# A change to a kernel

A Trainium2 kernel in raw Bass. Each change is traced through the code before it is run; then its result is given, and at the end why.

## The inputs

From the reference program:

~~~python
D_MODEL = 1024
BATCH = 1
SEQ = 512
DEPTH = 1
HEAD_DIM = 64
FOX_HEADS = 8
NSA_HEADS = 8
NSA_KV_HEADS = 2
CMP_BLOCK = 32
CMP_STRIDE = 16
CMP_HIDDEN = 256
SLC_BLOCK = 64
SLC_TOPK = 16
WINDOW = 512
Q_BLOCK = 128
N_GROUPS = 4
EXPERTS_PER_GROUP = 4
N_EXPERTS = N_GROUPS * EXPERTS_PER_GROUP
TOP_K_IN_GROUP = 2
D_EXPERT = 512
RMS_EPS = 1e-6
NEG_INF = -1e30
FORCE_SCORE = 1e4
FOX_W = FOX_HEADS * HEAD_DIM
NSA_W = NSA_HEADS * HEAD_DIM
NSA_KV_W = NSA_KV_HEADS * HEAD_DIM
IN_COLS = (FOX_W, FOX_W, FOX_W, FOX_HEADS,
           NSA_W, NSA_KV_W, NSA_KV_W, NSA_KV_W, NSA_KV_W, NSA_KV_W, NSA_KV_W, 3 * NSA_HEADS,
           D_MODEL, D_MODEL)
D_IN = sum(IN_COLS)
A_HEADS = 8
A_HEAD_DIM = 64
A_WIDTH = A_HEADS * A_HEAD_DIM
DECAY_LORA = 64
ICLR_LORA = 64
DECAY_SCALE = 0.6065306597
GN_EPS = 64e-5
B_HEADS = 8
QK_NOPE_DIM = 64
QK_ROPE_DIM = 32
V_HEAD_DIM = 64
Q_LORA_RANK = 256
KV_LORA_RANK = 128
B_WIDTH = B_HEADS * V_HEAD_DIM
ROPE_THETA = 10000.0
NORM_EPS = 1e-6
def setup_inputs(seed=0):
    out = dict(first_inputs(seed))
    for name, value in second_inputs(seed + 1).items():
        if name != "x":
            out[name + "_2"] = value
    return out
def setup_inputs(seed=0):
    import zlib
    import numpy as np
    out = dict(_drawn_inputs(seed))
    spreads = {}
    factors = {'fox_q_g': 6.794,
     'fox_k_g': 3.632,
     'nsa_q_g': 7.496,
     'nsa_k_g': 5.155,
     'b_router': 8.0,
     'b_gate_2': 23.002,
     'k_k_2': 47.704,
     'gn_bias_2': 57.281,
     'g_q_2': 8.0,
     'g_kv_2': 6.847,
     'w0_2': 3.307,
     'w_decay_up_2': 5.807,
     'w_iclr_up_2': 2.775,
     'k_a_2': 8.0,
     'gn_gain_2': 8.0}
    for name, (base, spread) in spreads.items():
        noise = np.random.default_rng([zlib.crc32(name.encode()), seed]).standard_normal(out[name].shape)
        drawn = base * np.exp(spread * noise) if base else spread * noise
        out[name] = __import__('jax').numpy.asarray(drawn.astype(out[name].dtype))
    for name, factor in factors.items():
        out[name] = (out[name] * factor).astype(out[name].dtype)
    return out
~~~

## The kernel

This version passes the check below. Parts that the changes do not touch are left out, as marked.

~~~python
from contextlib import ExitStack
import numpy as np
import concourse.bass as bass
from concourse import mybir
F32 = mybir.dt.float32
BF16 = mybir.dt.bfloat16
U32 = mybir.dt.uint32
I32 = mybir.dt.int32
ALU = mybir.AluOpType
ACT = mybir.ActivationFunctionType
AX = mybir.AxisListType
EPS = 1e-6
# ... lines 13 to 16 left out
def constants():
    p = np.arange(128)
    parts, off = [], {}
# ... lines 20 to 52 left out
class Eng:
    def __init__(self, eng, own):
        self.eng, self.own, self.n, self.seen = eng, own, 0, {}
    def wait_ge(self, sem, n):
        if self.seen.get(sem.name, 0) < n:
            self.eng.wait_ge(sem, n)
            self.seen[sem.name] = n
    def after(self):
# ... lines 61 to 69 left out
class Psum:
    def __init__(self, banks, rings, full, empty):
        self.banks, self.rings, self.sfull, self.sfree = banks, rings, full, empty
        self.at = {r: 0 for r in rings}
        self.uses = [0] * len(banks)
        self.table = {}
# ... lines 76 to 78 left out
        assert key not in self.table, key
# ... lines 80 to 84 left out
    def ap(self, key):
        return self.banks[self.table[key][0]]
    def full(self, key):
        return self.sfull[self.table[key][0]]
    def free(self, key):
        return self.sfree[self.table[key][0]]
    def filled(self, key):
        b, u = self.table[key]
        return self.sfull[b], u
    def drained(self, key):
        b, u = self.table[key]
        return self.sfree[b], u
class Weights:
    def __init__(self, slots, sems):
        self.slots, self.sems, self.count = slots, sems, [0] * len(slots)
        self.table, self.before, self.held, self.ends, self.n = {}, {}, {}, {}, 0
    def plan(self, name, k, cols, loads=1, ring=(0, 1, 2)):
        s = ring[self.n % len(ring)]
        self.n += 1
        self.count[s] += 16 * loads
        self.before[name], self.held[s] = self.held.get(s), name
        v = self.slots[s][:, 0:k * cols].rearrange("p (k n) -> p k n", n=cols)
        self.table[name] = (s, v, self.count[s])
    def ap(self, name):
        return self.table[name][1]
    def sem(self, name):
        return self.sems[self.table[name][0]]
    def loaded(self, name):
        return self.sem(name), self.table[name][2]
    def last(self, name, key):
        self.ends[name] = key
    def old(self, name):
        return self.ends[self.before[name]] if self.before[name] else None
class Hand:
    def __init__(self, sem):
        self.sem, self.n = sem, 0
# ... lines 121 to 123 left out
def weave(first, second, every=1):
# ... lines 125 to 138 left out
def pipe(items, *stages):
    for _ in steps(items, *stages):
        pass
def after_steps(n, g):
    for _ in range(n):
        yield 1
    yield from g
class Place:
    def __init__(self, t, n, at=0):
        self.t, self.n, self.at = t, n, at
# ... lines 149 to 162 left out
def flat(ap):
    return ap.rearrange("p a b -> p (a b)")
def wcols(w, c0, n, rows=1024):
    return w[0:rows, c0:c0 + n].rearrange("(k p) n -> p k n", p=128)
def build(nc, a, coff, out, xs_dram, ys_dram):
    with ExitStack() as ctx:
        sem = lambda name: ctx.enter_context(nc.semaphore(name))
        pt, vt, st, gt = nc.tensor, nc.vector, nc.scalar, nc.gpsimd
        pe = Eng(nc.tensor, sem("tensor_own"))
        ve = Eng(nc.vector, sem("vector_own"))
        ac = Eng(nc.scalar, sem("scalar_own"))
        po = Eng(nc.gpsimd, sem("gpsimd_own"))
        sy = Eng(nc.sync, sem("sync_own"))
        ncst = sum(v[1] for v in coff.values())
        sb = lambda name, shape, dt=F32: ctx.enter_context(nc.sbuf_tensor(name, shape, dt))
# ... lines 178 to 183 left out
        X = sb("X", [128, 4, 1024])
        HT = sb("HT", [128, 8, 512])
        NW = 3
        CAP, OV = 96, 10
# ... lines 188 to 193 left out
        SM = sb("SM", [128, 1024])
        ARN = 29050
        AR = sb("AR", [128, ARN])
        banks = [ctx.enter_context(nc.psum_tensor(f"pb{i}", [128, 512], F32))[:, :] for i in range(8)]
        P = Psum(banks, {"S": (0, 1, 2), "T": (3, 4, 5), "O": (6, 7)},
                 [sem(f"bank{i}_full") for i in range(8)], [sem(f"bank{i}_free") for i in range(8)])
        s_x = [sem(f"x{t}_loaded") for t in range(4)]
        s_const = sem("constants_loaded")
        s_rows = [sem(f"rows{i}_loaded") for i in range(2)]
# ... lines 203 to 219 left out
        s_bar = sem("stage_ends")
        s_x2 = sem("key_windows_copied")
        s_z = sem("zeros_written")
        s_win = sem("windows_ready")
        s_cmin = sem("compressed_scores_shifted")
# ... lines 225 to 230 stand in the diff
        s_slot = sem("slots_ready")
        s_oneh = sem("one_hots_ready")
        s_gath = [sem(f"tokens{i}_gathered") for i in range(3)]
# ... lines 234 to 268 left out
        s_mid = sem("middle_decays_ready")
        s_bg = [sem(f"gate_bias{i}_loaded") for i in range(2)]
# ... lines 271 to 280 left out
        s_out2 = sem("branch_rows_ready")
        s_added = sem("expert_rows_added")
        s_mix2 = sem("mixed_rows2_ready")
# ... lines 284 to 290 stand in the diff
        ALLT = range(4)
        mm = pt.matmul
        bar = {"n": 0}
        part = {}
        def barrier(e):
            e.eng.drain().then_inc(s_bar, 1)
            part[e.own.name] = part.get(e.own.name, 0) + 1
            e.wait_ge(s_bar, 4 * part[e.own.name])
# ... lines 299 to 307 left out
        def rstd_ac(m, y):
            ac.wait_ge(*mean_h.nxt())
            ac.chain(lambda: st.activation(y, m, ACT.Ln))
# ... lines 311 to 317 stand in the diff
        W.plan("nsa_c", 8, 256)
# ... lines 319 to 334 stand in the diff
                W.plan(("eu", step), 8, 512, 1, ering)
            if step > 0:
                W.plan(("ed", step - 1), 4, 1024, 1, ering)
        W.n = 0
        W.plan("latent", 8, 416)
        W.plan("uq", 2, 768)
        W.plan("ukv", 1, 1024)
        W.plan("z_b", 8, 512)
        W.plan("wa", 8, 128)
        W.plan("lora", 1, 512, 2)
        for name in ("rk", "rr", "rv", "z_a"):
            W.plan(name, 8, 512)
        for c in range(2):
            W.plan(("gate2", c, 1), 8, 512)
            W.plan(("up2", c, 1), 4, 512)
        for c in range(2):
            W.plan(("gate2", c, 0), 8, 512)
        W.plan("up2a", 4, 1024)
        W.plan(("w_o", 0), 8, 512)
        W.plan(("w_o", 1), 8, 512)
        def proj_pe(key, ring, lT, t, nk, w, c0, n):
            s = P.take(pe, ring, key)
            for k in range(nk):
                r = mm(s[:, 0:n], lT[:, k, t * 128:(t + 1) * 128], w[:, k, c0:c0 + n], start=k == 0, stop=k == nk - 1)
            r.then_inc(P.full(key), 1)
# ... lines 360 to 371 left out
        def start_sy():
            for t in ALLT:
                nc.sync.dma_start(X[:, t, :], a["x"][0, t * 128:(t + 1) * 128, :]).then_inc(s_x[t], 16)
# ... lines 375 to 377 left out
            nc.sync.dma_start(v[:, :, 0:8], wcols(w, 1536, 8)).then_inc(W.sem("gates"), 16)
            nc.sync.dma_start(v[:, :, 8:32], wcols(w, 2824, 24)).then_inc(W.sem("gates"), 16)
            sy.wait_ge(s_rowz, 1)
# ... lines 381 to 386 left out
        def start_po():
            po.wait_ge(s_rowz, 1)
# ... lines 389 to 398 left out
            gt.dma_start(ys_dram[OROW:2944, :].rearrange("(b p) d -> p b d", p=128),
                         AR[:, 22016:23040].unsqueeze(1).to_broadcast([128, 11, 1024])).then_inc(s_yz, 16)
            po.wait_ge(s_const, 16)
# ... lines 402 to 416 left out
            pe.wait_ge(*P.drained("columns"))
        def start_ac():
            both_tables()
# ... lines 420 to 429 stand in the diff
                c = slice(t, t + 1)
                st.activation(self.junk, X[:, t, :], ACT.Square, accum_out=self.ss[:, c]).then_inc(s_square, 1)
                rstd_ac(self.m[:, c], self.y[:, c])
            def scale_ve(self, t, stored=None):
# ... lines 434 to 436 left out
                if t > 1:
                    ve.wait_ge(*P.filled(("norm", self.tag, t - 2, 1)))
                    if stored is not None:
                        ve.wait_ge(stored, 16 * (t // 2))
                ve.after()
                vt.tensor_scalar(self.buf[:, t % 2, :], X[:, t, :], self.rs[:, c], None, ALU.mult).then_inc(s_xn, 1)
            def turn_pe(self, t):
# ... lines 444 to 449 left out
                    r.then_inc(P.full(("norm", self.tag, t, g)), 1)
            def turn_ve(self, t):
# ... lines 452 to 458 stand in the diff
            def turned(self, t, e):
                e.wait_ge(*P.drained(("norm", self.tag, t, 0)))
                e.wait_ge(*P.drained(("norm", self.tag, t, 1)))
        class HeadTurn:
            def __init__(self, scr, nh):
                self.sq = [scr.take(nh * 64) for _ in range(2)]
                self.u = [scr.take(512) for _ in range(2)]
                self.nh, self.twice = nh, 8 // nh
                self.sm = [small.take(nh) for _ in range(4)]
                self.na = self.nv = self.np = 0
# ... lines 469 to 472 left out
            def norm_ve(self, src, free, s, turned):
# ... lines 474 to 477 left out
                ve.chain(lambda: vt.reduce_sum(ss, q.rearrange("p (h d) -> p h d", d=64), AX.X))
                ve.after()
                rstd_ve(rs, ss, 64, m, y, s)
                if turned is not None:
                    ve.wait_ge(*P.filled(turned))
# ... lines 483 to 494 left out
            def turn_pe(self, tag):
                u = self.u[self.np % 2]
                self.np += 1
                turn4_pe(("turn", *tag), u, 4)
            def turn_ac(self, tag, dst, t, gcol):
                key = ("turn", *tag)
                ac.wait_ge(*P.filled(key))
                st.activation(dst[:, :, t * 128:(t + 1) * 128], P.ap(key).rearrange("p (h q) -> p h q", q=128),
                              ACT.Copy, scale=PT[:, gcol:gcol + 1]).then_inc(P.free(key), 1)
# ... lines 504 to 507 left out
        class AttendPairs:
            tags = ("fox", "slc", "win")
            def __init__(self, scr, place):
                self.sc = [scr.take(2, 512) for _ in range(3)]
                self.pT = [scr.take(2, 512) for _ in range(2)]
                self.R = scr.take(512)
                self.nm = {i: place.take(8) for i in order_i}
                self.rs = {i: place.take(8) for i in order_i}
                self.ri = [place.take(8) for _ in range(2)]
# ... lines 517 to 520 left out
            def steps_pe(self, tag, qT, kT, V):
                def score(x):
# ... lines 523 to 528 left out
                    for hp in range(2):
                        mm(s[hp][:, L - 128:L], identb[:, :], causb[:, :], start=False, stop=True,
                           skip_group_check=True).then_inc(P.full(("s", tag, n, hp)), 1)
                def turn(x):
# ... lines 533 to 562 left out
            def steps_ve(self, tag, bias, gate, fin):
# ... lines 564 to 572 left out
                def turn(x):
                    L, n = (x["i"] + 1) * 128, x["n"]
                    ve.wait_ge(*P.filled(("t", tag, n, 0)))
                    vt.tensor_copy(self.pT[n % 2][:, 0, 0:L], P.ap(("t", tag, n, 0))[:, 0:L]).then_inc(
                        P.free(("t", tag, n, 0)), 1)
# ... lines 578 to 594 left out
            def steps_ac(self, tag):
# ... lines 596 to 607 left out
                def turn(x):
                    L, n = (x["i"] + 1) * 128, x["n"]
                    ac.wait_ge(*P.filled(("t", tag, n, 1)))
                    st.copy(self.pT[n % 2][:, 1, 0:L], P.ap(("t", tag, n, 1))[:, 0:L]).then_inc(
                        P.free(("t", tag, n, 1)), 1)
# ... lines 613 to 625 left out
        class Attend:
            def __init__(self, scr, place):
                self.p = [scr.take(512) for _ in range(3)]
                self.pT = [scr.take(512) for _ in range(3)]
                self.nm = {i: place.take(8) for i in order_i}
                self.rs = {i: place.take(8) for i in order_i}
            def steps_pe(self, tag, qT, kT, V, kd):
                def score(x):
# ... lines 634 to 637 left out
                    mm(s[:, L - 128:L], nidentb[:, :], causb[:, :], start=False, stop=True,
                       skip_group_check=True).then_inc(P.full(("s", tag, n)), 1)
                def turn(x):
                    i, n = x["i"], x["n"]
                    pe.wait_ge(*P.drained(("s", tag, n)))
                    s = P.take(pe, "T", ("t", tag, n))
                    for j in range(i + 1):
                        r = pt.transpose(s[:, j * 128:(j + 1) * 128], self.p[n % 3][:, j * 128:(j + 1) * 128], ident)
                    r.then_inc(P.full(("t", tag, n)), 1)
# ... lines 647 to 656 left out
            def steps_ve(self, tag, before, fin):
# ... lines 658 to 665 left out
                def turn(x):
                    i, n = x["i"], x["n"]
                    L = (i + 1) * 128
                    ve.wait_ge(*P.filled(("t", tag, n)))
                    vt.tensor_copy(self.pT[n % 3][:, 0:L], P.ap(("t", tag, n))[:, 0:L]).then_inc(
                        P.free(("t", tag, n)), 1)
# ... lines 672 to 688 left out
        def divide_ve(dst, key, rs, ri, gate=None):
# ... lines 690 to 698 left out
        def turn4_pe(key, src, n, ring="T"):
            s = P.take(pe, ring, key)
            for j in range(n):
                r = pt.transpose(s[:, j * 128:(j + 1) * 128], src[:, j * 128:(j + 1) * 128], ident)
            r.then_inc(P.full(key), 1)
        def turn4_ac(key, dst, t, n):
            ac.wait_ge(*P.filled(key))
            st.activation(dst[:, 0:n, t * 128:(t + 1) * 128], P.ap(key)[:, 0:n * 128].rearrange(
                "p (k q) -> p k q", q=128), ACT.Copy).then_inc(P.free(key), 1)
        w1 = a["w_in"][0]
        ar = Place(AR, ARN)
        foT = ar.take(4, 512)
        noT = ar.take(4, 512)
        base1 = ar.at
# ... lines 713 to 716 left out
        scr = Place(AR, ARN, ar.at)
# ... lines 718 to 734 left out
        def norm1_ac():
            def scale(t):
                ac.wait_ge(s_x[t], 16)
                norm1.scale_ac(t)
            pipe(ALLT, scale, None, None, lambda t: fox_v_ac(t) if t < 2 else None)
        def norm1_ve():
            def scale(t):
                ve.wait_ge(s_x[t], 16)
                norm1.scale_ve(t)
# ... lines 744 to 786 left out
        def heads_pe(name, tag, n0):
# ... lines 788 to 790 left out
            def turn(t):
                pe.wait_ge(*P.drained((name, t)))
                ht8.turn_pe((tag, t))
# ... lines 794 to 800 left out
        def heads_ve(name, tag, before, s):
            for t in ALLT:
                turned = ("turn", tag, t - 2) if t > 1 else (("turn", before, t + 2) if before else None)
# ... lines 804 to 869 left out
        def nsa_pe():
# ... lines 871 to 874 left out
            def turn(t):
                pe.wait_ge(s_head, t + 1)
                ht4.turn_pe(("nkv", t))
# ... lines 878 to 1033 left out
        def cmp_ve():
# ... lines 1035 to 1066 left out
            for i in ALLT:
# ... lines 1068 to 1081 left out
                vt.tensor_tensor(pv, pv, bc(nm8, 32), ALU.subtract).then_inc(s_cmin, 1)
# ... lines 1083 to 1092 left out
                vt.tensor_copy(flat(pcT[i % 2]), P.ap(("ct", i))[:, 0:256]).then_inc(P.free(("ct", i)), 1)
# ... lines 1094 to 1102 left out
        def local_fin(j):
            def fin(i, key, R):
# ... lines 1105 to 1110 left out
                ve.after()
# ... lines 1112 to 1117 left out
        def local_pe():
            for t in ALLT:
                for tag in ("nq", "nkv"):
                    pe.wait_ge(*P.drained(("turn", tag, t)))
            for j, tag in enumerate(("slc", "win")):
                yield from att.steps_pe(tag, lambda p: nq[:, p, :], lambda p: kT2[:, 2 * j + p // 2, :],
                                        lambda p, hp, jt: vT2[:, jt, j * 128 + (p // 2) * 64:j * 128 + (p // 2) * 64 + 64])
        def local_ve():
            ve.wait_ge(s_nb, 32)
            for j, tag in enumerate(("slc", "win")):
                gate = lambda i: gates[:, i, :].rearrange("p (h c) -> p h c", c=3)[:, :, 1 + j]
                yield from att.steps_ve(tag, bias, gate, local_fin(j))
# ... lines 1130 to 1209 stand in the diff
            def logits(t):
# ... lines 1211 to 1231 stand in the diff
                if t > 1:
                    ve.wait_ge(*P.filled(("lg", t - 2)))
                vt.tensor_copy(lgp[t % 2], P.ap(("lgp", t))[:, 0:128]).then_inc(P.free(("lgp", t)), 1)
            def logits(t):
# ... lines 1236 to 1243 stand in the diff
        m1, m2, m3 = small.take(4), small.take(4), small.take(4)
        g1, gx = small.take(4, 4), small.take(4, 4)
        oh = small.take(4, 4)
# ... lines 1247 to 1252 left out
        p1, p2, ps_ = small.take(4), small.take(4), small.take(4)
# ... lines 1254 to 1262 left out
        op_ = Place(AR, ARN, 26456)
# ... lines 1264 to 1277 left out
        def route_ve():
# ... lines 1279 to 1286 left out
            vt.tensor_tensor(g1, gl, bc(m1, 4), ALU.subtract).then_inc(s_rt, 1)
# ... lines 1288 to 1296 left out
            vt.reduce_max(m3, e2, AX.X).then_inc(s_rt, 1)
# ... lines 1298 to 1403 left out
        ar = Place(AR, ARN, 4 * 4096)
# ... lines 1405 to 1411 left out
        def moe_pe():
            def turn(b):
# ... lines 1414 to 1475 left out
        def moe_ve():
            def turn(b):
# ... lines 1478 to 1542 left out
        def moe_po():
            def fetch(b):
# ... lines 1545 to 1550 left out
                at = bass.IndirectOffsetOnAxis(ap=slots[0:CAP, b:b + 1], axis=0)
# ... lines 1552 to 1665 left out
        ar = Place(AR, ARN)
# ... lines 1667 to 1675 left out
        scr = Place(AR, ARN, ar.at)
# ... lines 1677 to 1710 left out
            def scale(t):
                add_rows_ve(t)
                norm3.scale_ve(t)
# ... lines 1714 to 1716 left out
            def scale(t):
                ac.wait_ge(s_added, t + 1)
                norm3.scale_ac(t)
# ... lines 1720 to 1730 left out
        c1 = float(np.float32(6.28125))
# ... lines 1732 to 1882 left out
        ar = Place(AR, ARN, base2)
# ... lines 1884 to 2578 left out
        def last_ac():
# ... lines 2580 to 2583 left out
            for c in range(2):
                for t in ALLT:
                    ac.wait_ge(*P.filled(("wo2", c, t)))
                    st.copy(yo[:, t, c * 512:(c + 1) * 512], P.ap(("wo2", c, t))).then_inc(P.free(("wo2", c, t)), 1)
# ... lines 2588 to 2593 left out
        def last_ve():
            for t in ALLT:
# ... lines 2596 to 2602 left out
                vt.tensor_tensor(yo[:, t, :], yo[:, t, :], X[:, t, :], ALU.add).then_inc(s_yo, 1)
        def last_po():
            gt.dma_start(X[:, :, :], xv).then_inc(s_fin, 16)
            gt.dma_start(gpb, a["g_post_2"].unsqueeze(0).to_broadcast([128, 1024])).then_inc(s_fin, 16)
        def last_sy():
            for t in ALLT:
                sy.wait_ge(s_yo, t + 1)
                nc.sync.dma_start(outv[:, t, :], yo[:, t, :]).then_inc(s_out, 16)
            sy.wait_ge(s_out, 64)
# ... lines 2612 to 2639 left out
        def vector_first():
# ... lines 2641 to 2650 left out
            ffn_norm_ve()
            route_ve()
            moe_ve()
        def gpsimd_first():
            start_po()
# ... lines 2656 to 2662 stand in the diff
                po.wait_ge(s_yst[i], 32 * 3 * 8)
        def load(name, src):
            if W.old(name) is not None:
                sy.wait_ge(*P.filled(W.old(name)))
            nc.sync.dma_start(W.ap(name), src).then_inc(W.sem(name), 16)
        def experts_in(name, b):
            return a[name][0, b].rearrange("(k p) n -> p k n", p=128)
        def sync_first():
            start_sy()
            for name, c0 in (("fox_v", 1024), ("fox_q", 0), ("fox_k", 512), ("nsa_q", 1544), ("nsa_kv", 2312)):
                load(name, wcols(w1, c0, 512))
            load("nsa_c", wcols(w1, 2056, 256))
# ... lines 2675 to 2706 stand in the diff
            mla_pe()
            mla_att_pe()
            barrier(pe)
# ... lines 2710 to 2739 left out
        def gpsimd_second():
            add_rows_po()
            barrier(po)
            rwkv_zero_po()
            po.wait_ge(s_keep, 16)
            barrier(po)
            chunk_start_po()
            chunks_po()
            barrier(po)
            last_po()
        def sync_second():
# ... lines 2751 to 2755 left out
            sy.wait_ge(*P.filled(W.old("lora")))
# ... lines 2757 to 2803 left out
    for key, arr in arrays.items():
# ... lines 2805 to 2811 left out
~~~

## The check

Each version is built for the chip and then run in the instruction-level simulator with its race detector on. The run must end, and the outputs must be finite and agree with the reference within bounds. A version can fail by a data race, a semaphore race, a deadlock, NaN or inf, wrong values, a read of memory that it has not written, or a refusal by the build. The simulator fills memory that was never written with NaN and refuses most reads of bytes that still belong to an earlier tile. The race detector takes semaphore waits and drains, with what follows from them, as order. Queue order serves between TensorE's matmuls and transposes, except in the row-tile case below; on another engine it does not order a compute instruction's write after an earlier compute instruction's read, whatever the distance. It also counts as data races, when nothing orders them, two engines on one PSUM bank and 32-partition quadrant, reads included; two matmuls from different row tiles of one tiling mode into one bank and quadrant; and two Pool instructions in which different Q7 cores both read or both write the same 16 partitions, the cores being counted from each operand's start partition. A wait on an engine's compute instruction covers its earlier compute instructions. Most reads of SBUF or PSUM bytes last written under another tensor's name are refused, padding included.

## Change 1, to the kernel above

~~~diff
--- before.py
+++ after.py
@@ -225,6 +225,13 @@
         s_cexp = sem("compressed_exponentials")
         s_mx = sem("compressed_weights_ready")
         s_mix = sem("mixed_rows_ready")
+        s_left = sem("left_sums_ready")
+        s_right = sem("right_sums_ready")
+        s_part = sem("products_ready")
+        s_first = sem("first_products_copied")
+        s_sum7 = sem("product_sums_ready")
+        s_sg = sem("merge_gates_ready")
+        s_fadd = sem("first_products_added")
         s_rt = sem("routing_to_scalar")
         s_rta = sem("routing_from_scalar")
         s_pick = sem("picks_ready")
@@ -284,7 +291,7 @@
         s_fin = sem("final_rows_loaded")
         s_yo = sem("final_rows_ready")
         s_out = sem("rows_stored")
-        s_wt = [sem(f"weights{i}_loaded") for i in range(NW + 5)]
+        s_wt = [sem(f"weights{i}_loaded") for i in range(NW + 6)]
         small = Place(SM, 992)
         small_c = Place(SM, 1024, 992)
         smark = small.at
@@ -311,7 +318,7 @@
             ac.after()
             st.activation(y, y, ACT.Exp, scale=-0.5).then_inc(s_root, 1)
         W = Weights([Wt[:, i, :] for i in range(NW)] + [AR[:, 4096 * i:4096 * i + 4096] for i in range(4)]
-                    + [flat(HT)], s_wt)
+                    + [flat(HT), AR[:, 25344:25600]], s_wt)
         W.plan("gates", 8, 32, 2)
         for name in ("fox_v", "fox_q", "fox_k", "nsa_q", "nsa_kv"):
             W.plan(name, 8, 512)
@@ -319,16 +326,16 @@
         for nm_ in ("k", "v"):
             W.plan(f"cmp1_{nm_}", 16, 256)
             W.plan(f"cmp2_{nm_}", 2, 64)
+        for b in range(2):
+            for c in range(2):
+                W.plan(("gate", c, b), 8, 512)
+            W.plan(("up", b), 4, 1024)
         for c in range(2):
-            for b in range(2):
-                W.plan(("gate", c, b), 8, 512)
-                W.plan(("up", c, b), 4, 512)
-        W.plan(("w_out", 0), 8, 512)
-        W.plan("router", 8, 32, 3)
-        W.plan(("w_out", 1), 8, 512)
+            W.plan(("w_out", c), 8, 512)
+        W.plan("router", 8, 32, 3, (8,))
         in_slot = lambda name: W.table[name][0]
         W.n = 0
-        ering = (6, 3, 4, in_slot(("w_out", 0)), in_slot(("w_out", 1)), 5, in_slot("router"), 7)
+        ering = (5, 4, in_slot(("up", 1)), 6, in_slot(("w_out", 0)), in_slot(("w_out", 1)), 7, 3)
         for step in range(17):
             if step < 16:
                 W.plan(("eg", step), 8, 512, 1, ering)
@@ -420,10 +427,12 @@
             ac.wait_ge(s_const, 16)
             ac.wait_ge(*P.drained("columns"))
         class Norm:
-            def __init__(self, tag, n, gcol, at):
+            def __init__(self, tag, n, gcol, at, junk_at=None, to=HT):
                 scr = Place(AR, ARN, at)
-                self.tag, self.n, self.gcol = tag, n, gcol
+                self.tag, self.n, self.gcol, self.to = tag, n, gcol, to
                 self.buf = scr.take(2, 1024)
+                if junk_at is not None:
+                    scr = Place(AR, ARN, junk_at)
                 self.junk = scr.take(1024)
                 self.ss, self.rs, self.m, self.y = (scr.take(4) for _ in range(4))
             def scale_ac(self, t):
@@ -452,7 +461,7 @@
                 for g in range(2):
                     key = ("norm", self.tag, t, g)
                     ve.wait_ge(*P.filled(key))
-                    vt.tensor_tensor(HT[:, 4 * g:4 * g + 4, t * 128:(t + 1) * 128],
+                    vt.tensor_tensor(self.to[:, 4 * g:4 * g + 4, t * 128:(t + 1) * 128],
                                      P.ap(key).rearrange("p (k q) -> p k q", q=128),
                                      bc(PT[:, self.gcol + 4 * g:self.gcol + 4 * g + 4], 128),
                                      ALU.mult).then_inc(P.free(key), 1)
@@ -1130,80 +1139,220 @@
         def local_ac():
             yield from att.steps_ac("slc")
             yield from att.steps_ac("win")
-        ar = Place(AR, ARN, base1)
-        mix = ar.take(4, 1024)
-        mixT = ar.take(8, 512)
-        ar.at = 4 * 4096
-        sg = [ar.take(512) for _ in range(3)]
-        tb = [ar.take(512) for _ in range(2)]
-        mitems = [(c, b, t) for c in range(2) for b in range(2) for t in ALLT]
-        mix_n = {x: n for n, x in enumerate(mitems)}
+        class Seven:
+            def __init__(self, tag, n, n_left, names, sums, firsts, after):
+                self.tag, self.n, self.nl, self.names, self.after = tag, n, n_left, names, after
+                self.S1, self.S2, self.S4 = sums[0:3]
+                self.T1, self.T2, self.T4 = sums[3:6]
+                self.p1 = firsts
+                self.b11, self.b21 = W.ap(names[0])[:, 0:4, :], W.ap(names[0])[:, 4:8, :]
+                self.b12, self.b22 = W.ap(names[1])[:, 0:4, :], W.ap(names[1])[:, 4:8, :]
+            def key(self, bank, i):
+                return (self.tag, bank, i)
+            def part(self, j, i):
+                return s_part, 8 * self.n + 2 * j + i + 1
+            def first(self, i):
+                return s_first, 2 * self.n + i + 1
+            def read(self, j, i):
+                return s_sum7, 6 * self.n + 2 * j + i + 1
+            def left(self, j):
+                return s_left, 4 * self.nl + j
+            def right(self, j):
+                return s_right, 4 * self.n + j
+            def left_po(self, A):
+                a11, a21, a12, a22 = A[:, 0:4, 0:256], A[:, 0:4, 256:512], A[:, 4:8, 0:256], A[:, 4:8, 256:512]
+                gt.tensor_tensor(self.S1, a21, a22, ALU.add).then_inc(s_left, 1)
+                po.wait_ge(*self.left(1))
+                gt.tensor_tensor(self.S2, self.S1, a11, ALU.subtract).then_inc(s_left, 1)
+                po.wait_ge(*self.left(2))
+                gt.tensor_tensor(self.S4, a12, self.S2, ALU.subtract).then_inc(s_left, 1)
+                gt.tensor_tensor(a21, a11, a21, ALU.subtract).then_inc(s_left, 1)
+            def right_po(self):
+                for name in self.names:
+                    po.wait_ge(*W.loaded(name))
+                if self.after is not None:
+                    po.wait_ge(*P.filled(self.after.key("y", 1)))
+                gt.tensor_tensor(self.T1, self.b12, self.b11, ALU.subtract).then_inc(s_right, 1)
+                po.wait_ge(*self.right(1))
+                gt.tensor_tensor(self.T2, self.b22, self.T1, ALU.subtract).then_inc(s_right, 1)
+                gt.tensor_tensor(self.b12, self.b22, self.b12, ALU.subtract).then_inc(s_right, 1)
+                po.wait_ge(*self.right(2))
+                gt.tensor_tensor(self.T4, self.b21, self.T2, ALU.subtract).then_inc(s_right, 1)
+            def steps_pe(self, A, ready=None):
+                half = lambda x, i: x[:, :, 128 * i:128 * i + 128]
+                a11, a21, a12, a22 = A[:, 0:4, 0:256], A[:, 0:4, 256:512], A[:, 4:8, 0:256], A[:, 4:8, 256:512]
+                def product(bank, l, r, go_on=False):
+                    for k in range(4):
+                        m = mm(bank, l[:, k, :], r[:, k, :], start=k == 0 and not go_on, stop=k == 3,
+                               skip_group_check=go_on)
+                    return m
+                for name in self.names:
+                    pe.wait_ge(*W.loaded(name))
+                banks = {}
+                for i in range(2):
+                    if ready is not None:
+                        ready(0, i)
+                    x = banks["x", i] = P.take(pe, "ST"[i], self.key("x", i))
+                    product(x, half(a11, i), self.b11).then_inc(s_part, 1)
+                    yield 1
+                for i in range(2):
+                    if ready is not None:
+                        ready(1, i)
+                    pe.wait_ge(*self.first(i))
+                    product(banks["x", i], half(a12, i), self.b21, True).then_inc(P.full(self.key("x", i)), 1)
+                    yield 1
+                pe.wait_ge(*self.right(1))
+                pe.wait_ge(*self.left(1))
+                for i in range(2):
+                    z = banks["z", i] = P.take(pe, "ST"[i], self.key("z", i))
+                    product(z, half(self.S1, i), self.T1).then_inc(s_part, 1)
+                    yield 1
+                pe.wait_ge(*self.right(2))
+                pe.wait_ge(*self.left(2))
+                for i in range(2):
+                    y = banks["y", i] = P.take(pe, "SO"[i], self.key("y", i))
+                    product(y, half(self.S2, i), self.T2).then_inc(s_part, 1)
+                    yield 1
+                pe.wait_ge(*self.left(3))
+                for i in range(2):
+                    pe.wait_ge(*self.read(0, i))
+                    product(banks["z", i], half(self.S4, i), self.b22, True).then_inc(P.full(self.key("z", i)), 1)
+                    yield 1
+                pe.wait_ge(*self.right(3))
+                pe.wait_ge(*self.left(4))
+                for i in range(2):
+                    pe.wait_ge(*self.read(1, i))
+                    product(banks["y", i], half(a21, i), self.b12, True).then_inc(s_part, 1)
+                    yield 1
+                pe.wait_ge(*self.right(4))
+                for i in range(2):
+                    pe.wait_ge(*self.read(2, i))
+                    product(banks["y", i], half(a22, i), self.T4, True).then_inc(P.full(self.key("y", i)), 1)
+                    yield 1
+                W.last(self.names[0], self.key("y", 1))
+                W.last(self.names[1], self.key("y", 1))
+            def first_ac(self, i, before):
+                ac.wait_ge(*self.part(0, i))
+                if before is not None:
+                    ac.wait_ge(*P.drained(before.key("y", i)))
+                st.copy(self.p1[i], P.ap(self.key("x", i))).then_inc(s_first, 1)
+        mix = Place(AR, ARN, base1).take(4, 1024)
+        sg1 = Place(AR, ARN, 8192).take(4, 1024)
+        mixT = HT
+        ar = Place(AR, ARN, 3 * 4096)
+        right_sums = [ar.take(4, 512) for _ in range(3)]
+        firsts = [ar.take(512) for _ in range(2)]
+        p5s = [ar.take(512) for _ in range(2)]
+        p6s = [ar.take(512) for _ in range(2)]
+        left_sums = [Place(AR, ARN, x).take(4, 256) for x in (22016, 23040, 24320)]
+        sums = left_sums + right_sums
+        gate7 = []
+        for b in range(2):
+            gate7.append(Seven(("mg", b), b, 0, [("gate", c, b) for c in range(2)], sums, firsts,
+                               gate7[0] if b else None))
+        out7 = Seven("wo", 2, 1, [("w_out", c) for c in range(2)], sums, firsts, gate7[1])
+        uitems = [(t, c) for t in ALLT for c in range(2)]
+        def gate_ready(b, t, c):
+            if t < 2 and c == 0:
+                return P.drained(gate7[b].key("x", t))
+            return s_sg, 6 * b + {(0, 1): 1, (1, 1): 2, (2, 1): 3, (3, 1): 4, (2, 0): 5, (3, 0): 6}[(t, c)]
+        def merge_left_po():
+            po.wait_ge(*P.filled(("cmp1", 1)))
+            gate7[0].left_po(HT)
+        def merge_po():
+            for b in range(2):
+                gate7[b].right_po()
+        def up_go_pe(b, x):
+            t, c = x
+            pe.wait_ge(*W.loaded(("up", b)))
+            proj_pe(("mu", b, x), "S", (foT, noT)[b], t, 4, W.ap(("up", b)), 512 * c, 512)
+            W.last(("up", b), ("mu", b, x))
+        def mix_turn_pe(x):
+            t, c = x
+            pe.wait_ge(s_mix, uitems.index(x) + 1)
+            turn4_pe(("mt", x), mix[:, t, c * 512:(c + 1) * 512], 4)
         def merge_pe():
-            def go(x):
-                c, b, t = x
-                pe.wait_ge(*W.loaded(("gate", c, b)))
-                proj_pe(("mg", x), "S", HT, t, 8, W.ap(("gate", c, b)), 0, 512)
-                pe.wait_ge(*W.loaded(("up", c, b)))
-                proj_pe(("mu", x), "O", (foT, noT)[b], t, 4, W.ap(("up", c, b)), 0, 512)
-                W.last(("gate", c, b), ("mg", x))
-                W.last(("up", c, b), ("mu", x))
-            def turn(x):
-                c, b, t = x
-                if b == 1:
-                    pe.wait_ge(s_mix, 4 * c + t + 1)
-                    turn4_pe(("mt", c, t), mix[:, t, c * 512:(c + 1) * 512], 4)
-            pipe(mitems, go, turn)
+            for _ in gate7[0].steps_pe(HT):
+                pass
+            for x in uitems:
+                up_go_pe(0, x)
+            for _ in gate7[1].steps_pe(HT):
+                pass
+            for n, x in enumerate(uitems):
+                up_go_pe(1, x)
+                if n > 0:
+                    mix_turn_pe(uitems[n - 1])
         def merge_ac():
-            def go(x):
-                n = mix_n[x]
-                ac.wait_ge(*P.filled(("mg", x)))
-                if n > 2:
-                    ac.wait_ge(*P.drained(("mu", mitems[n - 3])))
-                st.activation(sg[n % 3], P.ap(("mg", x)), ACT.Sigmoid).then_inc(P.free(("mg", x)), 1)
-            def turn(x):
-                c, b, t = x
-                if b == 1:
-                    turn4_ac(("mt", c, t), mixT[:, 4 * c:4 * c + 4, :], t, 4)
-            pipe(mitems, go, turn)
+            for b, to in enumerate((mix, sg1)):
+                g = gate7[b]
+                for i in range(2):
+                    g.first_ac(i, gate7[0] if b else None)
+                for i in range(2):
+                    ac.wait_ge(*P.filled(g.key("x", i)))
+                    st.activation(to[:, i, 0:512], P.ap(g.key("x", i)), ACT.Sigmoid).then_inc(P.free(g.key("x", i)), 1)
+                for t, c, ready in ((0, 1, P.drained(g.key("z", 0))), (1, 1, P.drained(g.key("z", 1))),
+                                    (2, 1, g.read(2, 0)), (3, 1, g.read(2, 1)),
+                                    (2, 0, P.drained(g.key("y", 0))), (3, 0, P.drained(g.key("y", 1)))):
+                    s = to[:, t, c * 512:(c + 1) * 512]
+                    ac.wait_ge(*ready)
+                    st.activation(s, s, ACT.Sigmoid).then_inc(s_sg, 1)
+            for t, c in uitems:
+                turn4_ac(("mt", (t, c)), mixT[:, 4 * c:4 * c + 4, :], t, 4)
         def merge_ve():
-            for x in mitems:
-                c, b, t = x
-                n = mix_n[x]
-                m = mix[:, t, c * 512:(c + 1) * 512]
-                ve.wait_ge(*P.filled(("mu", x)))
-                ve.wait_ge(*P.drained(("mg", x)))
-                if b == 0:
-                    vt.tensor_tensor(m, P.ap(("mu", x)), sg[n % 3], ALU.mult).then_inc(P.free(("mu", x)), 1)
-                else:
-                    y = tb[n % 2]
-                    vt.tensor_tensor(y, P.ap(("mu", x)), sg[n % 3], ALU.mult).then_inc(P.free(("mu", x)), 1)
-                    ve.wait_ge(*P.drained(("mu", x)))
-                    ve.wait_ge(*P.drained(("mu", (c, 0, t))))
-                    vt.tensor_tensor(m, m, y, ALU.add).then_inc(s_mix, 1)
-        norm2 = Norm("n2", 1, 8, 23000)
+            for b, to in enumerate((mix, sg1)):
+                g = gate7[b]
+                x, y, z = ([P.ap(g.key(n, i)) for i in range(2)] for n in "xyz")
+                if b:
+                    ve.wait_ge(*gate7[0].read(2, 1))
+                for i in range(2):
+                    ve.wait_ge(*g.first(i))
+                    ve.wait_ge(*g.part(1, i))
+                    vt.tensor_tensor(p5s[i], z[i], firsts[i], ALU.add).then_inc(s_sum7, 1)
+                if b:
+                    ve.wait_ge(*P.drained(gate7[0].key("z", 1)))
+                for i in range(2):
+                    ve.wait_ge(*g.part(2, i))
+                    vt.tensor_tensor(p6s[i], y[i], firsts[i], ALU.add).then_inc(s_sum7, 1)
+                for i in range(2):
+                    ve.wait_ge(*P.filled(g.key("z", i)))
+                    ve.wait_ge(*g.read(1, i))
+                    vt.tensor_tensor(to[:, i, 512:1024], z[i], p6s[i], ALU.add).then_inc(P.free(g.key("z", i)), 1)
+                for i in range(2):
+                    ve.wait_ge(*g.part(3, i))
+                    vt.tensor_tensor(to[:, 2 + i, 512:1024], y[i], p5s[i], ALU.add).then_inc(s_sum7, 1)
+                for i in range(2):
+                    ve.wait_ge(*P.filled(g.key("y", i)))
+                    vt.tensor_tensor(to[:, 2 + i, 0:512], y[i], firsts[i], ALU.add).then_inc(P.free(g.key("y", i)), 1)
+                for t, c in uitems:
+                    key = ("mu", b, (t, c))
+                    s, m = (v[:, t, c * 512:(c + 1) * 512] for v in (to, mix))
+                    ve.wait_ge(*P.filled(key))
+                    ve.wait_ge(*gate_ready(b, t, c))
+                    vt.tensor_tensor(s, P.ap(key), s, ALU.mult).then_inc(P.free(key), 1)
+                    if b:
+                        ve.wait_ge(*P.drained(key))
+                        ve.wait_ge(*P.drained(("mu", 0, (t, c))))
+                        vt.tensor_tensor(m, m, s, ALU.add).then_inc(s_mix, 1)
+        HT2 = AR[:, 0:4096].rearrange("p (k n) -> p k n", n=512)
+        norm2 = Norm("n2", 1, 8, 19456, 26456, HT2)
         small.at = smark
         lg = small.take(4, 20)
-        lgp = [Place(AR, ARN, 26200).take(256)[:, 128 * i:128 * i + 128] for i in range(2)]
-        def w_out_pe(c, t):
-            pe.wait_ge(*W.loaded(("w_out", c)))
-            for cc in range(2):
-                pe.wait_ge(*P.drained(("mt", cc, 3)))
-            proj_pe(("wo", c, t), "S", mixT, t, 8, W.ap(("w_out", c)), 0, 512)
-            W.last(("w_out", c), ("wo", c, t))
-        def w_out_ve(c, t):
-            xs = X[:, t, c * 512:(c + 1) * 512]
-            ve.wait_ge(*P.filled(("wo", c, t)))
-            vt.tensor_tensor(xs, P.ap(("wo", c, t)), xs, ALU.add).then_inc(P.free(("wo", c, t)), 1)
+        lgp = [Place(AR, ARN, 25600).take(256)[:, 128 * i:128 * i + 128] for i in range(2)]
         def ffn_norm_pe():
-            for t in ALLT:
-                w_out_pe(0, t)
+            def ready(c, i):
+                pe.wait_ge(*P.drained(("mt", (i, c))))
+            w = out7.steps_pe(mixT, ready)
+            next(w)
+            mix_turn_pe(uitems[-1])
+            for _ in range(11):
+                next(w)
             def parts(t):
                 norm2.turned(t, pe)
                 pe.wait_ge(*W.loaded("router"))
                 s = P.take(pe, "S", ("lgp", t))
                 for k in range(8):
                     o = 32 * (k % 4)
-                    r = mm(s[o:o + 32, 0:128], W.ap("router")[:, k, :], HT[:, k, t * 128:(t + 1) * 128],
+                    r = mm(s[o:o + 32, 0:128], W.ap("router")[:, k, :], HT2[:, k, t * 128:(t + 1) * 128],
                            start=k < 4, stop=k > 3)
                 r.then_inc(P.full(("lgp", t)), 1)
                 W.last("router", ("lgp", t))
@@ -1211,21 +1360,57 @@
                 pe.wait_ge(*P.drained(("lgp", t)))
                 s = P.take(pe, "S", ("lg", t))
                 mm(s[:, 0:20], lgp[t % 2], C["eye32"], start=True, stop=True).then_inc(P.full(("lg", t)), 1)
-            pipe(ALLT, lambda t: w_out_pe(1, t), norm2.turn_pe, None, parts, logits)
+            norm2.turn_pe(0)
+            next(w)
+            norm2.turn_pe(1)
+            next(w)
+            next(w, None)
+            parts(0)
+            norm2.turn_pe(2)
+            parts(1)
+            logits(0)
+            norm2.turn_pe(3)
+            parts(2)
+            logits(1)
+            parts(3)
+            logits(2)
+            logits(3)
+        def row_ready(e, t):
+            e.wait_ge(*P.drained(out7.key("x", t) if t < 2 else out7.key("y", t - 2)))
+            e.wait_ge(*(P.drained(out7.key("z", t)) if t < 2 else out7.read(2, t - 2)))
         def ffn_norm_ac():
+            for i in range(2):
+                out7.first_ac(i, gate7[1])
             both_tables()
+            for t in ALLT:
+                row_ready(ac, t)
+                norm2.scale_ac(t)
+        def ffn_norm_ve():
+            x, y, z = ([P.ap(out7.key(n, i)) for i in range(2)] for n in "xyz")
+            low, high = ([X[:, t, 512 * c:512 * c + 512] for t in ALLT] for c in range(2))
+            for i in range(2):
+                ve.wait_ge(*P.filled(out7.key("x", i)))
+                vt.tensor_tensor(low[i], x[i], low[i], ALU.add).then_inc(P.free(out7.key("x", i)), 1)
+            for i in range(2):
+                ve.wait_ge(*out7.part(1, i))
+                ve.wait_ge(s_fadd, 6)
+                vt.tensor_tensor(high[2 + i], z[i], high[2 + i], ALU.add).then_inc(s_sum7, 1)
+            for i in range(2):
+                ve.wait_ge(*out7.part(2, i))
+                vt.tensor_tensor(high[i], y[i], high[i], ALU.add).then_inc(s_sum7, 1)
+            for i in range(2):
+                ve.wait_ge(*P.filled(out7.key("z", i)))
+                ve.wait_ge(*out7.read(1, i))
+                vt.tensor_tensor(high[i], z[i], high[i], ALU.add).then_inc(P.free(out7.key("z", i)), 1)
+            def with_third(i):
+                ve.wait_ge(*out7.part(3, i))
+                ve.wait_ge(*out7.read(0, i))
+                vt.tensor_tensor(high[2 + i], y[i], high[2 + i], ALU.add).then_inc(s_sum7, 1)
+            def with_last(i):
+                ve.wait_ge(*P.filled(out7.key("y", i)))
+                vt.tensor_tensor(low[2 + i], y[i], low[2 + i], ALU.add).then_inc(P.free(out7.key("y", i)), 1)
             def scale(t):
-                for c in range(2):
-                    ac.wait_ge(*P.drained(("wo", c, t)))
-                norm2.scale_ac(t)
-            pipe(ALLT, scale, None, None, None)
-        def ffn_norm_ve():
-            for t in ALLT:
-                w_out_ve(0, t)
-            def scale(t):
-                w_out_ve(1, t)
-                for c in range(2):
-                    ve.wait_ge(*P.drained(("wo", c, t)))
+                row_ready(ve, t)
                 norm2.scale_ve(t, s_spill[t % 2])
             def parts(t):
                 ve.wait_ge(*P.filled(("lgp", t)))
@@ -1236,8 +1421,35 @@
                 ve.wait_ge(*P.filled(("lg", t)))
                 vt.tensor_tensor(lg[:, t, :], P.ap(("lg", t))[:, 0:20], BR[:, 8:28],
                                  ALU.add).then_inc(P.free(("lg", t)), 1)
-            pipe(ALLT, scale, norm2.turn_ve, None, parts, logits)
+            scale(0)
+            with_third(0)
+            scale(1)
+            with_third(1)
+            norm2.turn_ve(0)
+            with_last(0)
+            scale(2)
+            norm2.turn_ve(1)
+            with_last(1)
+            parts(0)
+            scale(3)
+            norm2.turn_ve(2)
+            parts(1)
+            logits(0)
+            norm2.turn_ve(3)
+            parts(2)
+            logits(1)
+            parts(3)
+            logits(2)
+            logits(3)
         def ffn_norm_po():
+            out7.right_po()
+            for x in uitems:
+                po.wait_ge(*P.drained(("mt", x)))
+            out7.left_po(mixT)
+            for i in range(2):
+                po.wait_ge(*out7.first(i))
+                for s in (X[:, i, 512:1024], X[:, 2 + i, 512:1024], X[:, 2 + i, 0:512]):
+                    gt.tensor_tensor(s, s, firsts[i], ALU.add).then_inc(s_fadd, 1)
             for t in ALLT:
                 po.wait_ge(s_xn, 4 + t + 1)
                 gt.dma_start(xs_dram[t * 128:(t + 1) * 128, :], norm2.buf[:, t % 2, :]).then_inc(s_spill[t % 2], 16)
@@ -2656,7 +2868,9 @@
             fox_bias_po()
             barrier(po)
             nsa_po()
+            merge_left_po()
             barrier(po)
+            merge_po()
             ffn_norm_po()
             moe_po()
             for i in range(2):
@@ -2675,32 +2889,30 @@
             for nm_ in ("k", "v"):
                 load(f"cmp1_{nm_}", a[f"cmp_{nm_}_w1"][0].rearrange("(j p) n -> p j n", p=128))
                 load(f"cmp2_{nm_}", a[f"cmp_{nm_}_w2"][0].rearrange("(j p) n -> p j n", p=128))
+            for b, up in enumerate(("w_fox_up", "w_nsa_up")):
+                for c in range(2):
+                    load(("gate", c, b), wcols(w1, 2848 + 1024 * b + 512 * c, 512))
+                load(("up", b), a[up][0].rearrange("(k p) n -> p k n", p=128))
+                if b == 0:
+                    sy.wait_ge(s_bar, 8)
+                    v = W.ap("router")
+                    for c0, c1, name in ((0, 4, "w_group"), (4, 20, "w_router"), (20, 32, "w_router")):
+                        nc.sync.dma_start(v[:, :, c0:c1], a[name][0].rearrange("(k p) n -> p k n", p=128)[
+                            :, :, 0:c1 - c0]).then_inc(W.sem("router"), 16)
             for c in range(2):
-                for b, up in enumerate(("w_fox_up", "w_nsa_up")):
-                    load(("gate", c, b), wcols(w1, 2848 + 1024 * b + 512 * c, 512))
-                    load(("up", c, b), wcols(a[up][0], 512 * c, 512, 512))
-            load(("w_out", 0), wcols(a["w_out"][0], 0, 512))
+                load(("w_out", c), wcols(a["w_out"][0], 512 * c, 512))
             ahead = [(n, name, b) for step in range(17)
                      for n, name, b in (("eg", "w_gate", step), ("eu", "w_up", step), ("ed", "w_down", step - 1))
                      if 0 <= b < 16]
-            empty = {6: [], 3: [("mu", mitems[-1])], 4: [("mt", 1, 3)], 5: [("wo", 1, 3)],
-                     7: [("lgp", 3)]}
+            turned = ("mt", uitems[-1])
+            empty = {5: turned, 4: turned, 6: out7.key("z", 1), 7: out7.key("y", 1), 3: ("lgp", 3)}
             def load_expert(n, name, b):
                 if W.old((n, b)) is None:
-                    for key in empty[in_slot((n, b))]:
-                        sy.wait_ge(*P.filled(key))
+                    sy.wait_ge(*P.filled(empty[in_slot((n, b))]))
                 load((n, b), experts_in(name, b))
-            sy.wait_ge(s_bar, 8)
-            load_expert(*ahead[0])
-            sy.wait_ge(*P.filled(W.old("router")))
-            v = W.ap("router")
-            for c0, c1, name in ((0, 4, "w_group"), (4, 20, "w_router"), (20, 32, "w_router")):
-                nc.sync.dma_start(v[:, :, c0:c1], a[name][0].rearrange("(k p) n -> p k n", p=128)[:, :, 0:c1 - c0]).then_inc(
-                    W.sem("router"), 16)
-            load(("w_out", 1), wcols(a["w_out"][0], 512, 512))
-            for i, x in enumerate(ahead[1:]):
+            for i, x in enumerate(ahead):
                 load_expert(*x)
-                if i == 24:
+                if i == 25:
                     over_count_sync()
         def tensor_second():
             latent_norm_pe()
~~~

### Trace

**Step 1. The hunks in order.**
- Seven semaphores are added: `s_left`, `s_right`, `s_part`, `s_first`, `s_sum7`, `s_sg`, `s_fadd`.
- `s_wt` grows to NW + 6 = 9. `W` gains slot 8 = AR 25344:25600.
- The plan is reordered, router moves to ring (8,), and `ering` changes.
- `Norm` gets `junk_at` and `to`.
- Class `Seven` replaces the merge and w_out products. Left sums sit at AR 22016, 23040, 24320; right sums at 12288..18432; firsts, p5s, p6s at 18432..21504.
- norm2.buf moves to 19456, junk to 26456, lgp to 25600, and HT2 is AR 0:4096.
- The PE, ACT and VE orders of the FFN norm are written out. Pool adds firsts to X.
- The sync loads and `empty` change.

**Step 2. Algebra.** With S1=a21+a22, S2=S1-a11, S4=a12-S2, S3=a11-a21 (stored in a21), T1=b12-b11, T2=b22-T1, T3=b22-b12 (stored in b12) and T4=b21-T2:
- x = a11·b11 + a12·b21 = C11.
- z = S1·T1, then + S4·b22; C12 = z + y(S2·T2) + first.
- C22 = y(S2T2+S3T3) + S1T1 + first.
- C21 = y(+a22·T4) + first; with T4 = b21-T2 the sign is plus.

This is Winograd's form. Gate 1 reuses the altered HT, but `steps_pe` uses a21 only as S3, so `n_left` 0 for both gates is right.

**Step 3. Slots.** Counting n from gates: cmp2_v is n=10, slot 1. Then gate(0,0) 2, gate(1,0) 0, up0 1, gate(0,1) 2, gate(1,1) 0, up1 1, w_out0 2, w_out1 0, router 8 (3 loads, 48). `ering` = (5,4,1,6,2,0,7,3), eight distinct slots. First uses: eg0→5, eu0→4, eg1→1 (old up1), eu1→6, ed0→2, eg2→0, eu2→7, ed1→3. `ahead` has the same order. `empty` covers exactly 5, 4, 6, 7, 3. `i == 25` over `ahead` is the old 24 over `ahead[1:]`.

**Step 4. May a slot load overtake a reader?**
- Slots 4 and 5 are mix and sg1. mt (3,1) filled follows s_mix 8, VE's last read of sg1.
- Slot 6 holds T1 and T2. PE reads both before the second z product. Pool's T4 read of T2 precedes out7.left_po, and that product follows `left(3)`, so the Pool read is covered.
- Slot 7 is HT; y 1 filled is its last reader, after `left(4)`.
- Slot 3 is HT2; lgp 3 ends it.
- Gate slot reuse waits for y 1, after `right(4)`, which covers Pool's in-place b12 write.

**Step 5. Counters.** `s_part` has 8 per instance: x 1,2; z 3,4; y 5,6; y again 7,8, matching 8n+2j+i+1. `s_sum7` has 6: VE issues p5, p6, then the y+p5s pair; for out7 it is high[2+i], high[i], `with_third`. `s_right` has 4 per n. `s_left` has 4 for the gates and 5..8 for out7. `s_sg` per b runs (0,1),(1,1),(2,1),(3,1),(2,0),(3,0), the map in `gate_ready`. Bank full and free each rise once per use.

**Step 6. PSUM banks.** S gives x0, z0, y0 three different banks; x1 and z1 are in T; y1 is in O. Each accumulating product follows its reader: `first(i)` for x, `read(0,i)` for z, `read(1,i)` and `read(2,i)` for y. The skill's PSUM page allows a synchronised read in mid-group and says that `first_mm` clears bits in a bank; no other group opens in a held bank. VE reads z only after part 1 and again after full. No two engines meet there.

**Step 7. Pool hazards.** T2 waits `right(1)`. The write of b12 follows that wait, so T1's read of b12 is done. The write of a21 follows `left(2)`, which covers S1's read. T4 waits `right(2)`. A later instance waits for the previous y 1. All operands are SBUF, starting at partition 0. GPSIMD's inability to reach PSUM is respected.

**Step 8. Vector and Scalar buffers.** For b=1, p5s is rewritten after gate 0 `read(2,1)`, and p6s after z 1 drained. firsts is rewritten by ACT after y i drained, its last reader. norm2.buf over p5s and p6s: PE waited gate 1's `read(2,1)` before anything VE later awaits from out7. The in-place sigmoid is ordered by drained, read and s_sg. `m` += `s` waits for its own drained key.

**Step 9. HT as mixT.** Does ACT write HT while gate 1 reads it? mt (0,0) is taken after all of gate 1 in PE order, and ACT waits for its fill. Not a race. out7 x i needs K chunks 0:4 of token tile i, mt (i,0); the second half needs mt (i,1); `ready` waits exactly for those. left_po waits for all eight.

**Step 10. X.** Pool adds firsts to high[i], high[2+i], low[2+i]; VE alone touches low[i] first. VE waits s_fadd 6 before any of the other regions. high[i] waits `read(1,i)` and high[2+i] waits `read(0,i)`. `row_ready` waits for the last add of both halves, for ACT too.

**Step 11. Deadlock in the FFN norm.** There are 14 yields: 1, then 11, then 13 and 14, and `next(w, None)` ends the generator and records `W.last`. PE: turn 0, product 13 (needs `with_third(0)`), turn 1, product 14, parts 0, turn 2. VE: scale 0, third 0, scale 1, third 1, turn 0, last 0, scale 2, turn 1, last 1, parts 0, scale 3, turn 2. ACT row 2 needs `with_last(0)`, which VE issues before scale 2. scale 2 needs Pool's spill of row 0, which depends only on s_xn 5 and the adds. S ring: lgp0, lgp1, lg0 take the x0, z0, y0 banks, all drained; lgp3 takes lg0's bank after VE logits 0. Nothing circles, provided that the norm turn does not need both O banks while y1 is held; its ring is in left-out lines.

**Step 12. Merge deadlock.** x0 of out7 is issued before the last mix turn; ACT finishes turn4 first and then copies firsts. The mix turn waits s_mix, whose inputs are mu items already issued. Sync issues the first up before waiting on s_bar 8, and no engine needs gate 1 weights before that barrier. No cycle appears.

**Step 13. Left sums before the barrier.** `merge_left_po` writes AR 22016..24064 and 24320..25344 while local attention may run, after cmp1 1. AR 22016:23040 was also the source of the zero DMA counted by `s_yz`. The scratch placement and the s_yz wait are left out. The placement skips 24064:24320, which is consistent with a live neighbour there, but proves nothing. HT's readers are TensorE projections, whose order relative to cmp1 is also hidden. This stays open.

**Step 14. Moved buffers.** HT2 overwrites foT and noT after PE's last mu, by norm filled. Router is loaded after s_bar 8, beside S4's end at 25344. junk at 26456 shares op_'s range, but `route_ve` comes after lg 3, hence after all of norm2's statistics. The read of lgp is by VE's own writes. All writers precede their readers.

**Step 15. Weighing.** No printed line gives a fault. The riskiest new access is the write of S1 at 22016 before the barrier: the printed `P.filled(("cmp1", 1))` closes it only in part, and a race there would be the first failure. Among fully visible accesses, the riskiest is Pool's add into X, closed by `ve.wait_ge(s_fadd, 6)`. The forecast is a pass.

Verdict before the run: it passes the check (chance of passing: 77 in 100).

### Result

The version passed the check. It also gave the right result on a Trainium2 chip.

## Why change 1 passed

A near version failed with a data race:

~~~text
RaceCondition: Single-core race (core 0)
READ(SM) without proper synchronization with prior op WRITE(SM) which is Activation instruction #508, but this READ is only synchronized with Activation instructions through #507.
Prior Instruction I-10497 : ACT Activation out=[dt.float32@SM_set+80:[[1024, 128], [1, 64]]] in=[dt.float32@SM_set+80:[[1024, 128], [1, 64]], 0, -0.6065306597, 0] func=ActivationFunctionType.Exp  update:S[middle_decays_ready]++1
[cut]
~~~

From that version to this one:

~~~diff
--- before.py
+++ after.py
@@ -230,5 +230,5 @@
         s_part = sem("products_ready")
         s_first = sem("first_products_copied")
-        s_mid = sem("product_sums_ready")
+        s_sum7 = sem("product_sums_ready")
         s_sg = sem("merge_gates_ready")
         s_fadd = sem("first_products_added")
@@ -1155,5 +1155,5 @@
                 return s_first, 2 * self.n + i + 1
             def read(self, j, i):
-                return s_mid, 6 * self.n + 2 * j + i + 1
+                return s_sum7, 6 * self.n + 2 * j + i + 1
             def left(self, j):
                 return s_left, 4 * self.nl + j
@@ -1308,10 +1308,10 @@
                     ve.wait_ge(*g.first(i))
                     ve.wait_ge(*g.part(1, i))
-                    vt.tensor_tensor(p5s[i], z[i], firsts[i], ALU.add).then_inc(s_mid, 1)
+                    vt.tensor_tensor(p5s[i], z[i], firsts[i], ALU.add).then_inc(s_sum7, 1)
                 if b:
                     ve.wait_ge(*P.drained(gate7[0].key("z", 1)))
                 for i in range(2):
                     ve.wait_ge(*g.part(2, i))
-                    vt.tensor_tensor(p6s[i], y[i], firsts[i], ALU.add).then_inc(s_mid, 1)
+                    vt.tensor_tensor(p6s[i], y[i], firsts[i], ALU.add).then_inc(s_sum7, 1)
                 for i in range(2):
                     ve.wait_ge(*P.filled(g.key("z", i)))
@@ -1320,5 +1320,5 @@
                 for i in range(2):
                     ve.wait_ge(*g.part(3, i))
-                    vt.tensor_tensor(to[:, 2 + i, 512:1024], y[i], p5s[i], ALU.add).then_inc(s_mid, 1)
+                    vt.tensor_tensor(to[:, 2 + i, 512:1024], y[i], p5s[i], ALU.add).then_inc(s_sum7, 1)
                 for i in range(2):
                     ve.wait_ge(*P.filled(g.key("y", i)))
@@ -1395,8 +1395,8 @@
                 ve.wait_ge(*out7.part(1, i))
                 ve.wait_ge(s_fadd, 6)
-                vt.tensor_tensor(high[2 + i], z[i], high[2 + i], ALU.add).then_inc(s_mid, 1)
+                vt.tensor_tensor(high[2 + i], z[i], high[2 + i], ALU.add).then_inc(s_sum7, 1)
             for i in range(2):
                 ve.wait_ge(*out7.part(2, i))
-                vt.tensor_tensor(high[i], y[i], high[i], ALU.add).then_inc(s_mid, 1)
+                vt.tensor_tensor(high[i], y[i], high[i], ALU.add).then_inc(s_sum7, 1)
             for i in range(2):
                 ve.wait_ge(*P.filled(out7.key("z", i)))
@@ -1406,5 +1406,5 @@
                 ve.wait_ge(*out7.part(3, i))
                 ve.wait_ge(*out7.read(0, i))
-                vt.tensor_tensor(high[2 + i], y[i], high[2 + i], ALU.add).then_inc(s_mid, 1)
+                vt.tensor_tensor(high[2 + i], y[i], high[2 + i], ALU.add).then_inc(s_sum7, 1)
             def with_last(i):
                 ve.wait_ge(*P.filled(out7.key("y", i)))
~~~

The easiest break was the name of the semaphore that counts product sums. `build` is one long function, and its helpers look up a Python variable when they run. The near version bound `s_mid = sem("product_sums_ready")`, but further down the same scope stands `s_mid = sem("middle_decays_ready")`. The later binding wins. `read` and every `.then_inc(s_mid, 1)` in the merge and w_out code therefore used `middle_decays_ready`.

The three `Seven` instances raise it 6 times each, 18 in all, from VectorE. The merge stayed consistent with itself, since `read` counts from zero. The second branch did not: a wait there for `middle_decays_ready` was likely met by those 18, before ScalarE's `Exp` had written SM.

The message fits. Activation #508 is I-10497, whose update is `S[middle_decays_ready]++1`, and the read of SM is "only synchronized with Activation instructions through #507". The reading instruction and its wait are cut or left out, so that half is inferred.

`s_sum7 = sem("product_sums_ready")` keeps the two counts apart. The rule comes from the code: one variable name, bound twice, gives one semaphore to both users.

The trace in hindsight. The forecast was right. Steps 5 to 10 decided it by pairing counts, banks and buffer reuse with waits; the recount agrees (8, 6 and 4 increments per use, 14 products, slots `(5,4,1,6,2,0,7,3)`). One sentence of step 14 is false: `lgp` is written by VectorE but read by TensorE, in `logits`, after `pe.wait_ge(*P.drained(("lgp", t)))`. That wait orders the read, so the step's conclusion stands.

The gap is in step 5: it recounts `s_sum7` but never asks whether any of the seven new names is bound again below, which is the near version's fault.

Step 11 left the norm turn's ring open, step 12 found no cycle, and step 13 left open the scratch under the left sums, the `s_yz` wait and HT's earlier readers. All rested partly on left-out lines. The pass settles them for the checker, and the right result on the chip found no harm in that run.

To carry over. When a change adds a semaphore variable to a long builder function whose helpers run later, check that no other line in that scope binds the same name; otherwise its increments can satisfy another stage's waits.
